# A change to a kernel

A Trainium2 kernel in Tile. Each change is traced through the code before it is run; then its result is given, and at the end why.

## The inputs

From the reference program:

~~~python
D_MODEL = 1024
BATCH = 1
SEQ = 1024
DEPTH = 1
DEC_BATCH = 8
DEC_SEQ = 1
PAST_LEN = 2048
PAGE_SIZE = 128
N_MEM = 256
SB_HEADS = 8
SB_HEAD_DIM = 64
SB_WIDTH = SB_HEADS * SB_HEAD_DIM
SB_BIAS_INIT = -6.0
CONV_WIDTH = D_MODEL // 2
CONV_K = 3
XA_HEADS = 4
XA_HEAD_DIM = D_MODEL // 8
XA_WIDTH = XA_HEADS * XA_HEAD_DIM
D_FF = 4 * D_MODEL
Q_BLOCK = 128
N_BRANCH = 3
RMS_EPS = 1e-6
IN_COLS = 3 * SB_WIDTH + 3 * CONV_WIDTH + XA_WIDTH
IN_SPLITS = tuple(np.cumsum([SB_WIDTH, SB_WIDTH, SB_WIDTH, CONV_WIDTH, CONV_WIDTH, CONV_WIDTH])[:].tolist())
kernel_name = 'stickbreak_shortconv_memxattn_hybrid_step'
_drawn_inputs = setup_inputs
def setup_inputs(seed: int = 0) -> dict:
    key = jax.random.key(seed)
    ks = jax.random.split(key, 32)
    n_pages = PAST_LEN // PAGE_SIZE
    n_phys = (DEC_BATCH * n_pages * 5) // 4
    nrm = lambda k, shp, s: jax.random.normal(k, shp, jnp.float32) * s
    gain = lambda k: 1.0 + nrm(k, (DEPTH, D_MODEL), 0.05)
    page_table = jax.random.permutation(ks[7], n_phys)[:DEC_BATCH * n_pages].reshape(DEC_BATCH, n_pages).astype(jnp.int32)
    return {
        'x_prompt': nrm(ks[0], (BATCH, SEQ, D_MODEL), 1.0),
        'x_sample': nrm(ks[1], (DEC_BATCH, DEC_SEQ, D_MODEL), 1.0),
        'mem_prompt': nrm(ks[2], (BATCH, N_MEM, D_MODEL), 1.0),
        'cache_k_pages': nrm(ks[3], (DEPTH, n_phys, PAGE_SIZE, SB_HEADS, SB_HEAD_DIM), 1.0),
        'cache_v_pages': nrm(ks[4], (DEPTH, n_phys, PAGE_SIZE, SB_HEADS, SB_HEAD_DIM), 1.0),
        'page_table': page_table,
        'cache_mem_k': nrm(ks[5], (DEPTH, DEC_BATCH, N_MEM, XA_HEADS, XA_HEAD_DIM), 1.0),
        'cache_mem_v': nrm(ks[6], (DEPTH, DEC_BATCH, N_MEM, XA_HEADS, XA_HEAD_DIM), 1.0),
        'state_conv': nrm(ks[8], (DEPTH, DEC_BATCH, CONV_K - 1, CONV_WIDTH), 1.0),
        'g_mix_pre': gain(ks[9]),
        'w_in': nrm(ks[10], (DEPTH, D_MODEL, IN_COLS), D_MODEL ** -0.5),
        'b_sb': SB_BIAS_INIT + nrm(ks[25], (DEPTH, SB_HEADS), 0.1),
        'w_conv': nrm(ks[11], (DEPTH, CONV_K, CONV_WIDTH), CONV_K ** -0.5),
        'g_mem': gain(ks[12]),
        'w_mem_kv': nrm(ks[13], (DEPTH, D_MODEL, 2 * XA_WIDTH), D_MODEL ** -0.5),
        'w_gate': nrm(ks[14], (DEPTH, D_MODEL, N_BRANCH * D_MODEL), D_MODEL ** -0.5),
        'b_gate': nrm(ks[15], (DEPTH, N_BRANCH * D_MODEL), 0.1),
        'w_sb_o': nrm(ks[16], (DEPTH, SB_WIDTH, D_MODEL), SB_WIDTH ** -0.5),
        'w_conv_o': nrm(ks[17], (DEPTH, CONV_WIDTH, D_MODEL), CONV_WIDTH ** -0.5),
        'w_xa_o': nrm(ks[18], (DEPTH, XA_WIDTH, D_MODEL), XA_WIDTH ** -0.5),
        'w_o': nrm(ks[19], (DEPTH, D_MODEL, D_MODEL), D_MODEL ** -0.5),
        'g_mix_post': gain(ks[20]),
        'g_ffn_pre': gain(ks[21]),
        'w_up': nrm(ks[22], (DEPTH, D_MODEL, D_FF), D_MODEL ** -0.5),
        'w_down': nrm(ks[23], (DEPTH, D_FF, D_MODEL), D_FF ** -0.5),
        'g_ffn_post': gain(ks[24]),
    }
def setup_inputs(seed=0):
    import zlib
    import numpy as np
    out = dict(_drawn_inputs(seed))
    spreads = {}
    factors = {'b_sb': 8.0}
    for name, (base, spread) in spreads.items():
        noise = np.random.default_rng([zlib.crc32(name.encode()), seed]).standard_normal(out[name].shape)
        drawn = base * np.exp(spread * noise) if base else spread * noise
        out[name] = __import__('jax').numpy.asarray(drawn.astype(out[name].dtype))
    for name, factor in factors.items():
        out[name] = (out[name] * factor).astype(out[name].dtype)
    return out
~~~

## The kernel

This version passes the check below. Parts that the changes do not touch are left out, as marked.

~~~python
import heapq
from contextlib import ExitStack
import concourse.bass as bass
import concourse.tile as tile
from concourse import mybir
from concourse.masks import make_identity
F32 = mybir.dt.float32
F32R = mybir.dt.float32r
BF16 = mybir.dt.bfloat16
I32 = mybir.dt.int32
AF = mybir.ActivationFunctionType
ALU = mybir.AluOpType
AX = mybir.AxisListType
PSUM = bass.MemoryType.PSUM
DRAM = bass.MemoryType.DRAM
P = 128
D = 1024
KT = D // P
S = 1024
NB = 8
NT = S + NB
CHUNKS = ((0, 384), (384, 384), (768, 264))
# ... lines 23 to 25 left out
NMEM = 256
NPG = 16
EPS = 1e-6
XSC = 128.0 ** -0.5
NEG = -2.0 ** 100
G_POST, G_PRE, G_FFN, B_GATE, W_CONV, G_MIX, G_MEM = 0, 8, 16, 24, 48, 60, 68
def body(ctx, tc, I, O):
# ... lines 33 to 40 left out
    cmv = I["cache_mem_v"][0].rearrange("b (t p) h d -> b p t (h d)", p=P)
# ... lines 42 to 57 left out
    def pool(stack, name, bufs=1, **kw):
        return stack.enter_context(tc.tile_pool(name=name, bufs=bufs, reuse_waits="tile", **kw))
    nc.scalar.preload_act_table_set("natural_log_exp_and_others")
    dram = ctx.enter_context(tc.tile_pool(name="dram", bufs=1, space=DRAM))
# ... lines 62 to 64 left out
    qscr = dram.tile([2, NB, 512], F32, name="qscr")
    dscr = dram.tile([2, NB, 512], F32, name="dscr")
# ... lines 67 to 70 left out
    mkscr = dram.tile([4, P, 2, NMEM], F32, name="mkscr")
    mvscr = dram.tile([4, P, 2, 2, P], F32, name="mvscr")
    const = ctx.enter_context(tc.tile_pool(name="const", bufs=1))
    act = ctx.enter_context(tc.tile_pool(name="act", bufs=1))
    wp = ctx.enter_context(tc.tile_pool(name="wp", bufs=2))
# ... lines 76 to 83 left out
    ones_r = const.tile([P, P], F32R, name="ones_r")
    nc.vector.memset(ones_r.bitcast(F32), 1.0)
# ... lines 86 to 92 left out
    ptab = const.tile([1, NB * NPG], I32, name="ptab")
    def tok_rows(p, s, t0, rows):
        return p[t0:t0 + rows] if t0 < S else s[t0 - S:t0 - S + rows]
    def split(hi, lo, src, scale=None):
        if scale is None:
            nc.scalar.copy(out=hi, in_=src)
            nc.vector.tensor_tensor(out=lo, in0=src, in1=hi.bitcast(F32), op=ALU.subtract)
        else:
            nc.scalar.mul(out=hi, in_=src, mul=scale)
            nc.vector.scalar_tensor_tensor(out=lo, in0=src, scalar=scale, in1=hi.bitcast(F32),
                                           op0=ALU.mult, op1=ALU.subtract)
    def weights(src, pl=None, tag="w"):
        pl = pl or wp
        kt, n = src.shape[1], src.shape[2]
        assert kt * n == 1024
        raw = pl.tile([P, kt, n], F32, name=tag + "r")
        hi = pl.tile([P, kt, n], F32R, name=tag + "h")
        lo = pl.tile([P, kt, n], F32R, name=tag + "l")
        nc.sync.dma_start(out=raw, in_=src)
        split(hi, lo, raw)
        return hi, lo
    def wview(w, c0, n, k0=0, k1=None):
        return w.rearrange("(k p) n -> p k n", p=P)[:, k0:k1, c0:c0 + n]
# ... lines 116 to 122 left out
    def newton(r, v, t):
        nc.vector.tensor_tensor(out=t, in0=r, in1=r, op=ALU.mult)
        nc.vector.tensor_tensor(out=t, in0=t, in1=v, op=ALU.mult)
        nc.vector.tensor_scalar(out=t, in0=t, scalar1=-0.5, scalar2=1.5, op0=ALU.mult, op1=ALU.add)
        nc.vector.tensor_tensor(out=r, in0=r, in1=t, op=ALU.mult)
    class Stream:
        def __init__(self):
            self.t, self.seq, self.events, self.units, self.done = 0.0, 0, [], [], {"f"}
            self.cur = None
        def at(self, dt, fn):
# ... lines 133 to 142 stand in the diff
                    d = next(gen)
                except StopIteration:
                    return
                if isinstance(d, str):
                    self.when(d, step)
                else:
                    self.at(d, step)
            self.at(dt, step)
        def add(self, name, wfn, body):
            self.units.append((name, wfn, body))
        def _unit(self):
            if self.cur is None:
                if not self.units:
                    return None
                name, wfn, body = self.units.pop(0)
                wv = self.pre if self.pre is not None else wfn()
# ... lines 159 to 165 stand in the diff
        def _fire(self):
            while self.events and self.events[0][0] <= self.t:
                heapq.heappop(self.events)[2]()
        def run(self, stop=None):
            while True:
# ... lines 171 to 181 left out
                except StopIteration:
                    self.done.add(u[0])
                    self.cur = None
        def until(self, name):
            self.run(lambda: name in self.done)
    S_ = Stream()
    def cost(n):
        return 3 * n / 2.4
    def gemm(pp, xh, xl, evac, tag="g", order=range(NC)):
        def body(wv, nxt):
            nxt()
            for c in order:
                c0, cn = CHUNKS[c]
                ps = pp.tile([P, 512], F32, name=tag)[:, :cn]
# ... lines 196 to 206 stand in the diff
    pg = pool(pab, "ps_g", 2, space=PSUM)
    pf = ExitStack()
    sp_ = pool(pf, "fill", 6)
# ... lines 210 to 212 left out
    dp = pool(patt, "dec", 1)
    kvp = pool(patt, "kv", 3)
    z = dp.tile([P, NPG, NB * 8], F32, name="z")
    w = dp.tile([P, NPG, NB * 8], F32, name="w")
    xs = dp.tile([P, 2, NB * 4], F32, name="xs")
    xw = dp.tile([P, 2, NB * 4], F32, name="xw")
    def small(shape, dt=F32, name="sm"):
        return sp_.tile(shape, dt, name=name, tag="sm")
# ... lines 221 to 223 left out
    def norm_rows(src, rows):
        xt = np_.tile([P, D], F32, name="xt", bufs=6)
        nc.sync.dma_start(out=xt[:rows], in_=src)
        junk = np_.tile([P, D], F32, name="junk", bufs=1)
        ss = np_.tile([P, 3], F32, name="ss", bufs=6)[:rows]
        v, r, t = ss[:, 0:1], ss[:, 1:2], ss[:, 2:3]
        nc.scalar.activation(out=junk[:rows], in_=xt[:rows], func=AF.Square, accum_out=v)
        nc.vector.tensor_scalar(out=v, in0=v, scalar1=1.0 / D, scalar2=EPS, op0=ALU.mult, op1=ALU.add)
        nc.scalar.activation(out=r, in_=v, func=AF.Ln)
        nc.scalar.activation(out=r, in_=r, func=AF.Exp, scale=-0.5)
        newton(r, v, t)
        nc.vector.tensor_scalar(out=xt[:rows], in0=xt[:rows], scalar1=r, scalar2=None, op0=ALU.mult)
        return xt
    def norm_col(tiles, gcol, dh, dl, k):
# ... lines 238 to 245 left out
        nc.scalar.activation(out=dh[:, k], in_=zt[:, :n], func=AF.Copy, scale=g)
        nc.vector.scalar_tensor_tensor(out=dl[:, k], in0=zt[:, :n], scalar=g, in1=dh[:, k].bitcast(F32),
                                       op0=ALU.mult, op1=ALU.subtract)
# ... lines 249 to 258 left out
    nc.gpsimd.dma_start(out=ptab, in_=I["page_table"].rearrange("b n -> (b n)").unsqueeze(0))
# ... lines 260 to 262 left out
    memh = np1.tile([P, KT, NMEM], F32R, name="memh")
    meml = np1.tile([P, KT, NMEM], F32R, name="meml")
    for k in range(KT):
        norm_col(mem_rows, G_MEM, memh, meml, k)
    def norm_x():
        for c in (2, 0, 1):
# ... lines 269 to 273 left out
            S_.done.add(f"x{c}")
# ... lines 275 to 278 left out
        pt = p1.tile([P, 4, P], F32, name="f")
# ... lines 280 to 282 left out
    def mem_k(h):
        def body(wv, nxt):
            nxt()
            ps = pg.tile([P, 512], F32, name="g")[:, :NMEM]
            for k in range(KT):
                mm3(ps, wv[0][:, k], wv[1][:, k], memh[:, k], meml[:, k], k == 0, k == KT - 1)
                yield cost(NMEM)
            kf = np_.tile([P, NMEM], F32, name="mkf")
            nc.scalar.copy(out=kf, in_=ps)
# ... lines 292 to 297 stand in the diff
                    nc.tensor.transpose(out=pt[:, t], in_=kf[:, t * P:t * P + P], identity=ident)
                ko = np_.tile([P, 2, P], F32, name="mko")
                nc.vector.tensor_copy(out=ko, in_=pt[:, :2])
                nc.sync.dma_start(out=mk_prompt[:, h * P:(h + 1) * P].rearrange("(t p) d -> p t d", p=P), in_=ko)
            S_.at(1800, lambda: S_.when("f", late))
        return body
    mvps = {}
    def mem_v(hp, k0):
        def body(wv, nxt):
# ... lines 307 to 309 left out
            for k in range(4):
                for t in range(2):
                    ts = slice(t * P, t * P + P)
                    mm3(mvps[hp][t], memh[:, k0 + k, ts], meml[:, k0 + k, ts], wv[0][:, k], wv[1][:, k],
# ... lines 314 to 317 left out
            for t in range(2):
                vo = np_.tile([P, 256], F32, name="mvo")
                nc.scalar.copy(out=vo, in_=mvps[hp][t])
                nc.sync.dma_start(out=mv_prompt[t * P:t * P + P, hp * 256:hp * 256 + 256], in_=vo)
                mv = np_.tile([P, 2, 256], F32R, name="mv")
                split(mv[:, 0], mv[:, 1], vo)
                for i in range(2):
                    nc.sync.dma_start(out=mvscr[2 * hp:2 * hp + 2, :, i, t].rearrange("h p c -> p h c"),
# ... lines 326 to 331 stand in the diff
        nc.vector.tensor_copy(out=r, in_=pt[:NB, 0])
        nc.sync.dma_start(out=dst, in_=r)
    def qproj(pr):
        def ev(c, cs, ps):
            ts = slice(cs.start, min(cs.stop, S))
            n = ts.stop - ts.start
            qh, ql = small([P, 384], F32R, "qh")[:, :n], small([P, 384], F32R, "ql")[:, :n]
            split(qh, ql, ps[:, :n], 0.125)
            for i, t in enumerate((qh, ql)):
                nc.sync.dma_start(out=qhl[2 * pr:2 * pr + 2, i, :, ts], in_=t.bitcast(F32))
            if cs.stop > S:
                qd = small([P, NB], name="qd")
                nc.scalar.mul(out=qd, in_=ps[:, n:], mul=0.125)
                S_.at(2500, lambda: S_.when("f", lambda: rows_out(qd, qscr[0, :, P * pr:P * pr + P])))
        return gemm(pg, xh, xl, ev, order=(2, 0, 1))
    def kproj(pr):
        def ev(c, cs, ps):
            ts = slice(cs.start, min(cs.stop, S))
            n = ts.stop - ts.start
            kf = small([P, 384], name="kf")[:, :cs.stop - cs.start]
            nc.scalar.copy(out=kf, in_=ps)
            kh, kl = small([P, 384], F32R, "kh")[:, :n], small([P, 384], F32R, "kl")[:, :n]
# ... lines 354 to 359 stand in the diff
                for i, (o, rows) in enumerate(TILES[c]):
                    nc.tensor.transpose(out=pt[:rows, i], in_=kf[:, o:o + rows], identity=ident)
                m = n // P
                nc.vector.tensor_copy(out=ko[:, :m], in_=pt[:, :m])
                kc = slice(P * pr, P * pr + P)
                nc.sync.dma_start(out=k_prompt[ts, kc].rearrange("(t p) d -> p t d", p=P), in_=ko[:, :m])
                if m < len(TILES[c]):
                    nc.vector.tensor_copy(out=ko[:NB, m], in_=pt[:NB, m])
                    nc.sync.dma_start(out=k_sample[:, kc], in_=ko[:NB, m])
            S_.at(2500, lambda: S_.when("f", late))
        return gemm(pg, xh, xl, ev, order=(2, 0, 1))
    def vproj(half):
        cs = slice(half * 256, half * 256 + 256)
        def body(wv, nxt):
            wv, wb = wv
            nxt()
            ps = {}
            def acc(t, k0):
                c, o = t // 3, (t % 3) * P
                rows = P if t < 8 else NB
                wt = wb if k0 else wv
# ... lines 381 to 384 left out
            def ev(t):
                rows = P if t < 8 else NB
                vf = small([P, 256], name="vf")
                nc.scalar.copy(out=vf[:rows], in_=ps[t][:rows])
                nc.sync.dma_start(out=tok_rows(v_prompt, v_sample, t * P, rows)[:, cs], in_=vf[:rows])
                if t < 8:
                    vt = small([P, 384], F32R, name="vt").bitcast(F32)
                    vt = wk.tile([P, 2, 4, 64], F32R, name="vt", tag="th")
                    split(vt[:, :, 0:4:3], vt[:, :, 1:3], vf.rearrange("p (a e d) -> p a e d", e=2, d=64))
                    nc.sync.dma_start(out=vscr[4 * half:4 * half + 4, :, t].rearrange("h p c -> p h c"),
                                      in_=vt.bitcast(F32).rearrange("p a f d -> p (a f d)").rearrange("p (h c) -> p h c", h=4))
            for t in range(0, 8, 2):
                for i in (t, t + 1):
                    ps[i] = pg.tile([P, 512], F32, name="g")[:, :256]
                    yield from acc(i, 0)
                if t == 6:
                    ps[8] = p1.tile([P, 512], F32, name="f")[:, :256]
                    S_.done.discard("f")
                    yield from acc(8, 0)
                for i in (t, t + 1):
                    yield from acc(i, 4)
                    ev(i)
            yield from acc(8, 4)
            ev(8)
            S_.done.add("f")
        return body
    def gates(t):
        def ev(c, cs, ps):
            lg = small([P, 384], name="lg")[:, :cs.stop - cs.start]
            nc.scalar.activation(out=lg, in_=ps, func=AF.Identity, bias=vecs[:, B_GATE + t:B_GATE + t + 1])
            nc.sync.dma_start(out=lgscr[t][:, cs], in_=lg)
        return gemm(pg, xh, xl, ev)
    def xproj(h):
        def ev(c, cs, ps):
            ts = slice(cs.start, min(cs.stop, S))
            n = ts.stop - ts.start
            qh, ql = small([P, 384], F32R, "qh")[:, :n], small([P, 384], F32R, "ql")[:, :n]
            split(qh, ql, ps[:, :n])
            for i, t in enumerate((qh, ql)):
                nc.sync.dma_start(out=xqs[h, :, i, ts], in_=t.bitcast(F32))
            if cs.stop > S:
                qd = small([P, NB], name="qd")
                nc.scalar.copy(out=qd, in_=ps[:, n:])
                S_.at(2500, lambda: S_.when("f", lambda: rows_out(qd, qscr[1, :, P * h:P * h + P])))
        return gemm(pg, xh, xl, ev)
    def add_gemm(name, src, body):
        S_.add(name, lambda: weights(src), body)
    conv_t = {}
    def conv(f, part):
        def ev(c, cs, ps):
            if part == 0:
                if c == 0:
                    conv_t["cx"] = cp.tile([P, 2 + NT], F32, name="cx", bufs=1)
                    conv_t["cv"] = cp.tile([P, NT], F32, name="cv", bufs=1)
                    nc.gpsimd.memset(conv_t["cx"][:, 0:2], 0.0)
                nc.scalar.copy(out=conv_t["cx"][:, 2 + cs.start:2 + cs.stop], in_=ps)
                return
            cx, cv = conv_t["cx"], conv_t["cv"]
            if part == 1:
                o = cx[:, 2 + cs.start:2 + cs.stop]
                nc.vector.tensor_tensor(out=o, in0=ps, in1=o, op=ALU.mult)
# ... lines 446 to 448 left out
            nc.vector.tensor_tensor(out=cv[:, cs], in0=ps, in1=cv[:, cs], op=ALU.mult)
            if c == NC - 1:
                nc.sync.dma_start(out=yscr[4 + f], in_=cv)
        def taps(cx, cv):
            wc = [vecs[:, W_CONV + 4 * i + f:W_CONV + 4 * i + f + 1] for i in range(3)]
            o = cv[:, :S]
            nc.scalar.activation(out=o, in_=cx[:, 0:S], func=AF.Copy, scale=wc[0])
            for i in (1, 2):
                nc.vector.scalar_tensor_tensor(out=o, in0=cx[:, i:i + S], scalar=wc[i], in1=o,
                                               op0=ALU.mult, op1=ALU.add)
            o = cv[:, S:NT]
            sv = stT[:, f].rearrange("p (b i) -> p b i", i=2)
            nc.vector.tensor_scalar(out=o, in0=sv[:, :, 0], scalar1=wc[0], scalar2=None, op0=ALU.mult)
# ... lines 462 to 467 stand in the diff
                cn = small([10, P], name="cn")
                nc.vector.tensor_copy(out=cn, in_=pt[:10, 0])
                fs = slice(f * P, (f + 1) * P)
                nc.sync.dma_start(out=conv_prompt[:, fs], in_=cn[0:2])
                nc.sync.dma_start(out=conv_sample[:, 1, fs], in_=cn[2:10])
            S_.at(3000, lambda: S_.when("f", late))
        return gemm(pg, xh, xl, ev)
    def zblock(h, q, hk, hl, qi):
        L = P * (qi + 1)
        cuts = (0, L) if L <= 512 else (0, L // 2, L)
        bias = bsb[:, h:h + 1]
        a = wk.tile([P, 1024], F32, name="a")[:, :L]
        m = wk.tile([P, 1024], F32, name="m", bufs=4)[:, :L]
        d = wk.tile([P, 1024], F32, name="d", bufs=1)[:, :L]
        zs = []
        for k0, k1 in zip(cuts[:-1], cuts[1:]):
# ... lines 484 to 487 left out
            nc.tensor.matmul(out=zt[:, :kn - k0], lhsT=q, rhs=hl[:, k0:kn], start=False, stop=not diag)
# ... lines 489 to 493 left out
            nc.scalar.activation(out=a[:, k0:k1], in_=zz, func=AF.Abs, bias=bias)
            nc.scalar.activation(out=m[:, k0:k1], in_=zz, func=AF.Relu, bias=bias)
            zs.append((zz, k0, k1))
        nc.scalar.activation(out=a, in_=a, func=AF.Exp, scale=-1.0)
        nc.vector.tensor_scalar(out=d, in0=a, scalar1=1.0, scalar2=1.0, op0=ALU.add, op1=ALU.subtract)
        nc.gpsimd.tensor_tensor(out=d, in0=a, in1=d, op=ALU.subtract)
        nc.scalar.activation(out=a, in_=a, func=AF.Ln, bias=1.0)
# ... lines 501 to 503 left out
        for zz, k0, k1 in zs:
            nc.vector.scalar_tensor_tensor(out=m[:, k0:k1], in0=zz, scalar=bias, in1=m[:, k0:k1],
                                           op0=ALU.add, op1=ALU.subtract)
        nc.scalar.activation(out=m, in_=m, func=AF.Exp)
        return m
    ATT_NS = 74000.0
    LSUM = [(4 * qp + 3) * P for qp in range(4)]
    def attention():
        heads, hqs, ws = {}, {}, {}
        def load_k(h):
            hk = hd.tile([P, S], F32R, name="hk", bufs=1)
            hl = hd.tile([P, S], F32R, name="hl", bufs=1)
            for i, t in enumerate((hk, hl)):
                for j in range(2):
                    nc.sync.dma_start(out=t[64 * j:64 * j + 64].bitcast(F32), in_=khl[i, h])
            heads[h] = [hk, hl, None]
        def load_v(h):
            hv = hd.tile([P, 8, P], F32R, name="hv")
            nc.sync.dma_start(out=hv.bitcast(F32), in_=vscr[h])
            heads[h][2] = hv
        def load_q(p):
            h, qp = divmod(p, 4)
            hq = hd.tile([P, 256], F32R, name="hq", bufs=3)
            nc.sync.dma_start(out=hq.bitcast(F32), in_=qhl[h].rearrange("i d t -> (i d) t")[:, qp * 256:(qp + 1) * 256])
            hqs[p] = hq
        def qk(p, b):
            h, qp = divmod(p, 4)
            hk, hl, _ = heads[h]
            ws[p, b] = zblock(h, hqs[p][:, b * P:(b + 1) * P], hk, hl, 2 * qp + b)
# ... lines 533 to 536 left out
        def tr(p, r, av):
# ... lines 538 to 542 left out
            for j in range(2):
                for b in range(2):
                    if j0 + j <= 2 * qp + b:
                        nc.tensor.transpose(out=pt[:, j, b * P:(b + 1) * P],
                                            in_=ws[p, b][:, (j0 + j) * P:(j0 + j + 1) * P], identity=ident)
# ... lines 548 to 554 stand in the diff
            e = h % 2
            own = slice(64 * e, 64 * e + 64)
            oth = slice(64 - 64 * e, 128 - 64 * e)
            hv = heads[h][2]
            if r == 0:
                av[0] = p1.tile([P, 512], F32, name="av")[:, :256]
            th, tl = av[1 + r]
            for j in range(2):
                nc.tensor.matmul(out=av[0], lhsT=hv[:, 2 * r + j], rhs=th[:, j], start=(r + j == 0), stop=False)
                nc.tensor.matmul(out=av[0], lhsT=hv[:, 2 * r + j], rhs=tl[:, j], start=False, stop=(r == qp and j == 1))
                S_.t += 218
            if r == qp:
                tmp = wk.tile([P, 256], F32, name="yt2")
                nc.scalar.copy(out=tmp[own], in_=av[0][oth])
                nc.vector.tensor_tensor(out=tmp[own], in0=av[0][own], in1=tmp[own], op=ALU.add)
# ... lines 570 to 581 left out
        for p in range(32):
# ... lines 583 to 588 left out
            R = qp + 1
            nxt = LSUM[(qp + 1) % 4] / sum(LSUM)
            W = ATT_NS * (0.6 * nxt + 0.4 * R / 10)
            evs = []
            if p < 31:
                evs += [(0.0, qk, (p + 1, 0)), (0.42 * W, qk, (p + 1, 1))]
            else:
                W *= 0.5
# ... lines 597 to 603 stand in the diff
                yield max(0.0, t0 + t - S_.t)
                fn(*args)
            yield max(0.0, t0 + W - S_.t)
        S_.done.add("att")
    def xattn():
        for h in range(4):
            yield f"x{h}p"
            yield 5000
            mk = cp.tile([P, 2, NMEM], F32R, name="mk", bufs=1)
            mv = cp.tile([P, 2, 2, P], F32R, name="mv", bufs=1)
# ... lines 614 to 620 stand in the diff
                sc = p1.tile([P, 2, 256], F32, name="f")
                for j in range(2):
                    qs = slice(j * P, (j + 1) * P)
# ... lines 624 to 636 stand in the diff
                yield "f"
                pt = p1.tile([P, 2, 256], F32, name="f")
                for t in range(2):
                    for j in range(2):
                        nc.tensor.transpose(out=pt[:, t, j * P:(j + 1) * P], in_=pr[:, j, t * P:(t + 1) * P],
                                            identity=ident)
# ... lines 643 to 649 stand in the diff
                for t in range(2):
# ... lines 651 to 657 stand in the diff
    z4 = z.rearrange("p g (b h) -> p g b h", h=8)
    w4 = w.rearrange("p g (b h) -> p g b h", h=8)
# ... lines 660 to 666 stand in the diff
        t = kv_tile().rearrange("p (g c) -> p g c", g=2)
        with ExitStack() as order:
            if gathers:
                order.enter_context(tc.issue_after(gathers[-1].ins))
            for j in range(2):
                i = b * NPG + u * 2 + j
                v = nc.values_load(ptab[0:1, i:i + 1], engines=[nc.sync.engine], min_val=0, max_val=n_phys - 1)
                last = nc.sync.dma_start(out=t[:, j], in_=cache[bass.ds(v, 1)].rearrange("o p d -> (o p) d"))
# ... lines 675 to 687 stand in the diff
        nc.sync.dma_start(out=dscr[i, b:b + 1], in_=row)
    def dec_out(i, kt0):
        yd = kv_tile("yd")[:NB, :512]
        nc.sync.dma_start(out=yd, in_=dscr[i])
        yield 8000
        yield "f"
        pt = p1.tile([P, 4, P], F32, name="f")
        for f in range(4):
            nc.tensor.transpose(out=pt[:, f, :NB], in_=yd[:, f * P:(f + 1) * P], identity=ident[:NB, :NB])
            S_.t += 60
        yt = dp.tile([P, 4, NB], F32, name="yt")
        nc.vector.tensor_copy(out=yt, in_=pt[:, :, :NB])
        nc.sync.dma_start(out=yscr[kt0:kt0 + 4, :, S:NT].rearrange("k p t -> p k t"), in_=yt)
    def decode():
        yield "q3"
        yield 8000
        for b in range(NB):
            with low():
                qb = dp.tile([P, 512], F32, name="qb")
                nc.sync.dma_start(out=qb, in_=qscr[0, b].partition_broadcast(P))
            for u in range(8):
                with low():
                    t = pages(k_pages, b, u)
                    eng = nc.gpsimd if u % 4 == 3 else nc.vector
                    eng.tensor_tensor(out=t, in0=t, in1=qb.unsqueeze(1).to_broadcast([P, 2, 512]), op=ALU.mult)
                    nc.vector.tensor_reduce(out=z4[:, 2 * u:2 * u + 2, b, :],
                                            in_=t.rearrange("p g (h d) -> p g h d", d=64), axis=AX.X, op=ALU.add)
                yield KN_NS
        yield "x3p"
        for b in range(NB):
            with low():
                t = kv_tile().rearrange("p (t c) -> p t c", t=2)
                nc.sync.dma_start(out=t, in_=cmk[b])
                qb = dp.tile([P, 512], F32, name="qb")
                nc.sync.dma_start(out=qb, in_=qscr[1, b].partition_broadcast(P))
                nc.vector.tensor_tensor(out=t, in0=t, in1=qb.unsqueeze(1).to_broadcast([P, 2, 512]), op=ALU.mult)
                nc.vector.tensor_reduce(out=xs4[:, :, b, :], in_=t.rearrange("p t (h d) -> p t h d", d=P),
                                        axis=AX.X, op=ALU.add)
            yield KN_NS
        yield 4000
        zf = z.rearrange("p g (b h) -> p (g b) h", h=8)
        nc.vector.tensor_tensor(out=zf, in0=zf, in1=bsb.unsqueeze(1).to_broadcast([P, NPG * NB, 8]), op=ALU.add)
        zz = z.rearrange("p g c -> p (g c)")
        wf = w.rearrange("p g c -> p (g c)")
# ... lines 732 to 738 stand in the diff
            nc.vector.tensor_scalar(out=d, in0=a, scalar1=1.0, scalar2=1.0, op0=ALU.add, op1=ALU.subtract)
            nc.vector.tensor_tensor(out=d, in0=a, in1=d, op=ALU.subtract)
            nc.vector.tensor_tensor(out=m, in0=m, in1=d, op=ALU.add)
            nc.scalar.activation(out=a, in_=a, func=AF.Ln, bias=1.0)
# ... lines 743 to 745 left out
        for g0 in (12, 8, 4, 0):
# ... lines 747 to 751 left out
            st = dp.tile([P, 512], F32, name="st", tag="da", bufs=2)[:64]
            pr = pt[:64].rearrange("p g t -> p (g t)")
            nc.vector.tensor_tensor_scan(out=st[:, ::-1], data0=pr[:, ::-1], data1=zero[:64].to_broadcast([64, 512]),
# ... lines 755 to 762 left out
            gs = slice(g0, g0 + 4)
            nc.vector.tensor_tensor(out=w[:, gs], in0=z[:, gs], in1=pt[:, :4], op=ALU.subtract)
            nc.scalar.activation(out=w[:, gs], in_=w[:, gs], func=AF.Exp)
            yield 4000
        yield "f"
        pt = p1.tile([P, 4, P], F32, name="f")
# ... lines 769 to 771 left out
        mx = dp.tile([32, 2], F32, name="dmx")
        sm = mx[:, 1:2]
# ... lines 774 to 780 stand in the diff
        yield 8000
        yield "f"
        pt = p1.tile([P, 4, P], F32, name="f")
        for t in range(2):
# ... lines 785 to 801 stand in the diff
                    wv = w4[:, 2 * u:2 * u + 2, b, :].unsqueeze(3).to_broadcast([P, 2, 8, 64])
                    tv = t.rearrange("p g (h d) -> p g h d", d=64)
                    nc.vector.tensor_tensor(out=tv, in0=tv, in1=wv, op=ALU.mult)
                    if u == 0:
                        nc.gpsimd.tensor_tensor(out=acc, in0=t[:, 0], in1=t[:, 1], op=ALU.add)
                    else:
                        nc.gpsimd.tensor_tensor(out=t[:, 0], in0=t[:, 0], in1=t[:, 1], op=ALU.add)
# ... lines 809 to 817 stand in the diff
        add_gemm(f"mk{h}", wview(w_mkv, h * P, P), mem_k(h))
    for hp in range(2):
        for k0 in (0, 4):
            add_gemm(f"mv{hp}{k0}", wview(w_mkv, 512 + hp * 256, 256, k0, k0 + 4), mem_v(hp, k0))
    S_.spawn(norm_x())
# ... lines 823 to 826 left out
    cp = pool(patt, "pb_br", 2)
# ... lines 828 to 840 left out
    for f in range(4):
        for i, c0 in enumerate((2048, 2560, 1536)):
            add_gemm(f"c{f}{i}", wview(w_in, c0 + f * P, P), conv(f, i))
    for t in range(24):
        add_gemm(f"gate{t}", wview(w_gate, t * P, P), gates(t))
    S_.spawn(attention())
    S_.spawn(xattn())
    S_.spawn(decode())
# ... lines 849 to 852 left out
    def chunk_rstd(pl, pp, acc):
        n = acc.shape[1]
        sh = pl.tile([P, 384], F32R, name="sh", bufs=1)[:, :n]
        sl = pl.tile([P, 384], F32R, name="sl", bufs=1)[:, :n]
        split(sh, sl, acc)
        yield 2500
        ps = pp.tile([P, 512], F32, name="st", bufs=1)[:, :n]
        nc.tensor.matmul(out=ps, lhsT=ones_r, rhs=sh, start=True, stop=False)
        nc.tensor.matmul(out=ps, lhsT=ones_r, rhs=sl, start=False, stop=True)
# ... lines 862 to 865 left out
        nc.scalar.activation(out=r, in_=ps, func=AF.Ln, scale=1.0 / D, bias=eps)
        nc.vector.tensor_scalar(out=v, in0=ps, scalar1=1.0 / D, scalar2=EPS, op0=ALU.mult, op1=ALU.add)
        nc.scalar.activation(out=r, in_=r, func=AF.Exp, scale=-0.5)
        newton(r, v, t)
        return r
    def add_square(pl, acc, src, first, eng):
        if first:
            nc.scalar.activation(out=acc, in_=src, func=AF.Square)
        else:
            sq = pl.tile([P, 384], F32, name="sq")[:, :acc.shape[1]]
            nc.scalar.activation(out=sq, in_=src, func=AF.Square)
            eng.tensor_tensor(out=acc, in0=acc, in1=sq, op=ALU.add)
    mh, ml = act_tiles()
    with ExitStack() as pc:
# ... lines 880 to 885 left out
        def load_lg(bi, n):
            br = (1, 2, 0)[bi]
            lg = ck.tile([P, NT], F32, name="lg", bufs=3)
# ... lines 889 to 892 left out
        def load_ys(bi):
            br = (1, 2, 0)[bi]
            yss[bi] = []
            for k in range(4):
# ... lines 897 to 900 left out
                split(yh, yl, yr)
                yss[bi].append((yh, yl))
        def merge(bi, n2):
            def body(wv, nxt):
# ... lines 905 to 908 left out
                wh, wl = wv
                ys = yss[bi]
                for n in (n2, n2 + 1):
# ... lines 912 to 917 left out
                    ns = slice((n % 2) * P, (n % 2) * P + P)
                    pss = [pm.tile([P, 512], F32, name="m")[:, :cn] for _, cn in CHUNKS]
                    idx = [(c, k) for k in range(4) for c in range(NC)] if n == 0 else \
                        [(c, k) for c in range(NC) for k in range(4)]
                    for c, k in idx:
                        c0, cn = CHUNKS[c]
                        cs = slice(c0, c0 + cn)
                        ps = pss[c]
                        mm3(ps, wh[:, k, ns], wl[:, k, ns], ys[k][0][:, cs], ys[k][1][:, cs], k == 0, k == 3)
                        yield cost(cn)
                        if k < 3:
                            continue
                        if bi == 0:
                            nc.vector.tensor_tensor(out=macc[:, n, cs], in0=ps, in1=lg[:, cs], op=ALU.mult)
# ... lines 932 to 942 left out
    hh, hl = act_tiles()
# ... lines 944 to 949 left out
    wop = tc.tile_pool(name="pd_wo", bufs=KT, reuse_waits="tile", side="right")
    wop = pwo.enter_context(wop)
    wo = {}
    def load_wo(n):
        raw = wp.tile([P, KT, P], F32, name="wr")
        hi = wop.tile([P, KT, P], F32R, name="woh")
        lo = wop.tile([P, KT, P], F32R, name="wol")
# ... lines 957 to 959 left out
    def oproj(c, n):
        c0, cn = CHUNKS[c]
        def body(wv, nxt):
            if n == 0:
                mos[c] = (ck.tile([P, KT, 384], F32, name="mo")[:, :, :cn],
                          ck.tile([P, 384], F32, name="acc")[:, :cn])
# ... lines 966 to 970 left out
            mo, acc = mos[c]
# ... lines 972 to 982 left out
    def post(c):
        c0, cn = CHUNKS[c]
        mo, acc = mos[c]
# ... lines 986 to 992 left out
        acc = ck.tile([P, 384], F32, name="acc")[:, :cn]
# ... lines 994 to 1018 left out
    fr = tc.tile_pool(name="pe_r", bufs=1, reuse_waits="tile", side="right")
# ... lines 1020 to 1051 left out
    def wdown(f, pl=None):
        src = w_down[f * P:(f + 1) * P].unsqueeze(1)
# ... lines 1054 to 1056 left out
    def down(f0, wds, n, c):
        c0, cn = CHUNKS[c]
        cs = slice(c0, c0 + cn)
        ns = slice(n * P, n * P + P)
        ps = pw.tile([P, 512], F32, name="w")[:, :cn]
        for k, (wh, wl) in enumerate(wds):
# ... lines 1063 to 1080 left out
    def finish(c):
        c0, cn = CHUNKS[c]
# ... lines 1083 to 1092 left out
        for i, (o, rows) in enumerate(TILES[c]):
            yo = ys[:, i * D:(i + 1) * D] if (i + 1) * D <= KT * cn else wdp.tile([P, D], F32, name="dr")
# ... lines 1095 to 1132 left out
def kernel(**inputs):
# ... lines 1134 to 1137 left out
    arrays, I, O = {}, {}, []
    for name in _INS:
        a = np.ascontiguousarray(inputs[name])
        arrays[f"in_{name}"] = a
        I[name] = nc.dram_tensor(f"in_{name}", a.shape, mybir.dt.from_np(a.dtype), kind="ExternalInput").ap()
# ... lines 1143 to 1149 left out
~~~

## The check

Each version is built for the chip and then run in the instruction-level simulator with its race detector on. The run must end, and the outputs must be finite and agree with the reference within bounds. A version can fail by a data race, a semaphore race, a deadlock, NaN or inf, wrong values, a read of memory that it has not written, or a refusal by the build. The simulator fills memory that was never written with NaN and refuses most reads of bytes that still belong to an earlier tile. Tile gives a tile its slot at its first write; tiles of one tag take their slots in the order in which the code first writes them, while other ready work may be reordered; a deadlock over slots is found when the kernel is built. The race detector takes semaphore waits and drains, with what follows from them, as order. Queue order serves between TensorE's matmuls and transposes, except in the row-tile case below; on another engine it does not order a compute instruction's write after an earlier compute instruction's read, whatever the distance. It also counts as data races, when nothing orders them, two engines on one PSUM bank and 32-partition quadrant, reads included; two matmuls from different row tiles of one tiling mode into one bank and quadrant; and two Pool instructions in which different Q7 cores both read or both write the same 16 partitions, the cores being counted from each operand's start partition. A wait on an engine's compute instruction covers its earlier compute instructions. Most reads of SBUF or PSUM bytes last written under another tensor's name are refused, padding included.

## Change 1, to the kernel above

~~~diff
--- before.py
+++ after.py
@@ -133,10 +133,12 @@
             heapq.heappush(self.events, (self.t + dt, self.seq, fn))
             self.seq += 1
         def when(self, name, fn):
-            if name in self.done:
+            if name in self.done and (name != "f" or self.t >= self.f_next):
+                if name == "f":
+                    self.f_next = self.t + 4000
                 fn()
             else:
-                self.at(1000, lambda: self.when(name, fn))
+                self.at(500, lambda: self.when(name, fn))
         def spawn(self, gen, dt=0.0):
             def step():
                 try:
@@ -159,7 +161,7 @@
                 self.pre = None
                 self.cur = (name, body(wv, self._next))
             return self.cur
-        pre = None
+        pre, f_next = None, 0.0
         def _next(self):
             if self.units and self.pre is None and self.units[0][1] is not None:
                 self.pre = self.units[0][1]()
@@ -196,11 +198,19 @@
                 for k in range(KT):
                     mm3(ps, wv[0][:, k], wv[1][:, k], xh[c][:, k], xl[c][:, k], k == 0, k == KT - 1)
                     yield cost(cn)
-                evac(c, slice(c0, c0 + cn), ps)
+                with high():
+                    evac(c, slice(c0, c0 + cn), ps)
         return body
-    LOW = 40000
+    LOW, HIGH = 40000, 4000
     def low():
         return tc.high_priority(offset=-LOW)
+    def high():
+        return tc.high_priority(offset=HIGH)
+    def highp(fn):
+        def g():
+            with high():
+                fn()
+        return g
     pe_order = ctx.enter_context(tc.manual_schedule(engines={nc.tensor.engine}))
     xh, xl = act_tiles()
     pab = ExitStack()
@@ -292,6 +302,7 @@
             mk = np_.tile([P, 2, NMEM], F32R, name="mk")
             split(mk[:, 0], mk[:, 1], kf)
             nc.sync.dma_start(out=mkscr[h], in_=mk.bitcast(F32))
+            @highp
             def late():
                 pt = p1.tile([P, 4, P], F32, name="f")
                 for t in range(2):
@@ -326,6 +337,9 @@
                                       in_=mv[:, i].bitcast(F32).rearrange("p (h c) -> p h c", h=2))
         return body
     def rows_out(src, dst):
+        with high():
+            rows_out_(src, dst)
+    def rows_out_(src, dst):
         pt = p1.tile([P, 4, P], F32, name="f")
         nc.tensor.transpose(out=pt[:NB, 0], in_=src, identity=ident)
         r = small([NB, P], name="ro")
@@ -354,6 +368,7 @@
             split(kh, kl, kf[:, :n])
             for i, t in enumerate((kh, kl)):
                 nc.sync.dma_start(out=khl[i, 2 * pr:2 * pr + 2, :, ts], in_=t.bitcast(F32))
+            @highp
             def late():
                 pt = p1.tile([P, 4, P], F32, name="f")
                 ko = small([P, 3, P], name="ko")
@@ -462,6 +477,7 @@
             nc.vector.scalar_tensor_tensor(out=o, in0=sv[:, :, 1], scalar=wc[1], in1=o, op0=ALU.mult, op1=ALU.add)
             nc.vector.scalar_tensor_tensor(out=o, in0=cx[:, 2 + S:2 + NT], scalar=wc[2], in1=o,
                                            op0=ALU.mult, op1=ALU.add)
+            @highp
             def late():
                 pt = p1.tile([P, 4, P], F32, name="f")
                 nc.tensor.transpose(out=pt[:10, 0], in_=cx[:, S:2 + NT], identity=ident)
@@ -548,7 +564,8 @@
                         S_.t += 109
             th = wk.tile([P, 2, 256], F32R, name="th")
             tl = wk.tile([P, 2, 256], F32R, name="tl")
-            split(th, tl, pt)
+            with high():
+                split(th, tl, pt)
             av.append((th, tl))
         def pv(p, r, av):
             h, qp = divmod(p, 4)
@@ -597,7 +614,7 @@
             av = [None]
             for r in range(R):
                 t0 = (r + 0.1) / R * W
-                evs += [(t0, tr, (p, r, av)), (t0 + max(1800.0, min(3500.0, 0.6 * W / R)), pv, (p, r, av))]
+                evs += [(t0, tr, (p, r, av)), (t0 + max(2200.0, min(5500.0, 0.75 * W / R)), pv, (p, r, av))]
             evs.sort(key=lambda e: e[0])
             t0 = S_.t
             for t, fn, args in evs:
@@ -614,7 +631,7 @@
             nc.sync.dma_start(out=mk.bitcast(F32), in_=mkscr[h])
             nc.sync.dma_start(out=mv.bitcast(F32), in_=mvscr[h])
             for q0 in range(0, S, 256):
-                xq = cp.tile([P, 2, 256], F32R, name="xq")
+                xq = cp.tile([P, 2, 256], F32R, name="xq", bufs=1)
                 nc.sync.dma_start(out=xq.bitcast(F32), in_=xqs[h][:, :, q0:q0 + 256])
                 yield XA_NS
                 yield "f"
@@ -624,13 +641,14 @@
                     mm3(sc[:, j], xq[:, 0, qs], xq[:, 1, qs], mk[:, 0], mk[:, 1], True, True)
                     S_.t += cost(256)
                 mx = cp.tile([P, 2], F32, name="mx")
-                nc.vector.tensor_reduce(out=mx, in_=sc, axis=AX.X, op=ALU.max)
-                nc.vector.tensor_scalar(out=mx, in0=mx, scalar1=-XSC, scalar2=None, op0=ALU.mult)
                 sm = cp.tile([P, 2], F32, name="sm")
                 pr = cp.tile([P, 2, 256], F32, name="pr", bufs=1)
-                for j in range(2):
-                    nc.scalar.activation(out=pr[:, j], in_=sc[:, j], func=AF.Exp, scale=XSC, bias=mx[:, j:j + 1],
-                                         accum_out=sm[:, j:j + 1])
+                with high():
+                    nc.vector.tensor_reduce(out=mx, in_=sc, axis=AX.X, op=ALU.max)
+                    nc.vector.tensor_scalar(out=mx, in0=mx, scalar1=-XSC, scalar2=None, op0=ALU.mult)
+                    for j in range(2):
+                        nc.scalar.activation(out=pr[:, j], in_=sc[:, j], func=AF.Exp, scale=XSC, bias=mx[:, j:j + 1],
+                                             accum_out=sm[:, j:j + 1])
                 nc.vector.reciprocal(out=sm, in_=sm)
                 nc.vector.tensor_tensor(out=pr, in0=pr, in1=sm.unsqueeze(2).to_broadcast([P, 2, 256]), op=ALU.mult)
                 yield XA_NS
@@ -643,7 +661,8 @@
                         S_.t += 109
                 th = wk.tile([P, 2, 256], F32R, name="xth", tag="th")
                 tl = wk.tile([P, 2, 256], F32R, name="xtl", tag="tl")
-                split(th, tl, pt)
+                with high():
+                    split(th, tl, pt)
                 yield XA_NS
                 yield "f"
                 av = p1.tile([P, 512], F32, name="f")[:, :256]
@@ -651,7 +670,8 @@
                     mm3(av, mv[:, 0, t], mv[:, 1, t], th[:, t], tl[:, t], t == 0, t == 1)
                     S_.t += cost(256)
                 yo = cp.tile([P, 256], F32, name="yo", bufs=1)
-                nc.scalar.copy(out=yo, in_=av)
+                with high():
+                    nc.scalar.copy(out=yo, in_=av)
                 nc.sync.dma_start(out=yscr[8 + h][:, q0:q0 + 256], in_=yo)
         S_.done.add("xa")
     XA_NS = 7500.0
@@ -660,7 +680,7 @@
     xs4 = xs.rearrange("p t (b h) -> p t b h", h=4)
     xw4 = xw.rearrange("p t (b h) -> p t b h", h=4)
     gathers = []
-    KN_NS, VN_NS = 3700.0, 3000.0
+    KN_NS, VN_NS, DS_NS = 3700.0, 3200.0, 20000.0
     def kv_tile(name="kv"):
         return kvp.tile([P, 1024], F32, name=name, tag="kv")
     def pages(cache, b, u):
@@ -675,13 +695,16 @@
         gathers.append(last)
         return t
     def dec_sum(i, b, acc):
-        hi = kvp.tile([P, 1024], F32R, name="hl", tag="kv")
-        split(hi[:, :512], hi[:, 512:], acc)
-        yield 9000
+        yield DS_NS
+        hi = dp.tile([P, 512], F32R, name="dh", tag="da", bufs=2)
+        lo = dp.tile([P, 512], F32R, name="dl", tag="da", bufs=2)
+        with high():
+            split(hi, lo, acc)
+        yield 4000
         yield "f"
         ps = p1.tile([P, 512], F32, name="f")[:1]
-        nc.tensor.matmul(out=ps, lhsT=ones_r[:, 0:1], rhs=hi[:, :512], start=True, stop=False)
-        nc.tensor.matmul(out=ps, lhsT=ones_r[:, 0:1], rhs=hi[:, 512:], start=False, stop=True)
+        nc.tensor.matmul(out=ps, lhsT=ones_r[:, 0:1], rhs=hi, start=True, stop=False)
+        nc.tensor.matmul(out=ps, lhsT=ones_r[:, 0:1], rhs=lo, start=False, stop=True)
         S_.t += 430
         row = dp.tile([P, 512], F32, name="row", tag="qb")[:1]
         nc.scalar.copy(out=row, in_=ps)
@@ -732,7 +755,7 @@
         for i in (1, 0):
             zh, m = zz[:, i * 512:(i + 1) * 512], wf[:, i * 512:(i + 1) * 512]
             a = dp.tile([P, 512], F32, name="da", bufs=2)
-            d = dp.tile([P, 512], F32, name="dd")
+            d = dp.tile([P, 512], F32, name="dd", tag="va", bufs=3)
             nc.scalar.activation(out=a, in_=zh, func=AF.Abs)
             nc.scalar.activation(out=a, in_=a, func=AF.Exp, scale=-1.0)
             nc.vector.tensor_scalar(out=m, in0=zh, scalar1=0.0, scalar2=None, op0=ALU.max)
@@ -774,7 +797,7 @@
         mx = mx[:, 0:1]
         nc.vector.tensor_reduce(out=mx, in_=sv, axis=AX.X, op=ALU.max)
         nc.vector.tensor_scalar(out=mx, in0=mx, scalar1=-XSC, scalar2=None, op0=ALU.mult)
-        pr = dp.tile([P, 512], F32, name="va")[:32, :NMEM]
+        pr = dp.tile([P, 512], F32, name="va", bufs=3)[:32, :NMEM]
         nc.scalar.activation(out=pr, in_=sv, func=AF.Exp, scale=XSC, bias=mx, accum_out=sm)
         nc.vector.reciprocal(out=sm, in_=sm)
         nc.vector.tensor_scalar(out=pr, in0=pr, scalar1=sm, scalar2=None, op0=ALU.mult)
@@ -785,17 +808,7 @@
             nc.tensor.transpose(out=pt[:, t, :32], in_=pr[:, t * P:(t + 1) * P], identity=ident[:32, :32])
         nc.vector.tensor_copy(out=xw, in_=pt[:, :2, :32])
         for b in range(NB):
-            with low():
-                t = kv_tile().rearrange("p (t c) -> p t c", t=2)
-                nc.sync.dma_start(out=t, in_=cmv[b])
-                tv = t.rearrange("p t (h d) -> p t h d", d=P)
-                wv = xw4[:, :, b, :].unsqueeze(3).to_broadcast([P, 2, 4, P])
-                nc.vector.tensor_tensor(out=tv, in0=tv, in1=wv, op=ALU.mult)
-                nc.gpsimd.tensor_tensor(out=t[:, 0], in0=t[:, 0], in1=t[:, 1], op=ALU.add)
-            S_.spawn(dec_sum(1, b, t[:, 0]), 3000)
-            yield VN_NS
-        for b in range(NB):
-            acc = dp.tile([P, 512], F32, name="va")
+            acc = dp.tile([P, 512], F32, name="va", bufs=3)
             for u in range(8):
                 with low():
                     t = pages(v_pages, b, u)
@@ -809,9 +822,18 @@
                         nc.gpsimd.tensor_tensor(out=acc, in0=acc, in1=t[:, 0], op=ALU.add)
                 yield VN_NS
             S_.spawn(dec_sum(0, b, acc))
-            if b == 1:
-                S_.spawn(dec_out(1, 8))
-        yield 16000
+            accx = dp.tile([P, 512], F32, name="va", bufs=3)
+            with low():
+                t = kv_tile().rearrange("p (t c) -> p t c", t=2)
+                nc.sync.dma_start(out=t, in_=cmv[b])
+                tv = t.rearrange("p t (h d) -> p t h d", d=P)
+                wv = xw4[:, :, b, :].unsqueeze(3).to_broadcast([P, 2, 4, P])
+                nc.vector.tensor_tensor(out=tv, in0=tv, in1=wv, op=ALU.mult)
+                nc.gpsimd.tensor_tensor(out=accx, in0=t[:, 0], in1=t[:, 1], op=ALU.add)
+            S_.spawn(dec_sum(1, b, accx), VN_NS)
+            yield VN_NS
+        yield DS_NS + 12000
+        yield from dec_out(1, 8)
         yield from dec_out(0, 0)
         S_.done.add("dec")
     for h in range(4):
~~~

### Trace

1. The hunks, in order.
 - `when`: grants of "f" are spaced 4000 apart through `f_next`, with a 500 poll.
 - `pre, f_next`: class defaults.
 - `high`/`highp`: priority wrappers on the gemm `evac`, mem_k late, `rows_out`, kproj late, conv late, the attention and xattn splits, and the xattn softmax and copy.
 - pv offset: 2200..5500, factor 0.75.
 - `xq`: bufs 2 to 1.
 - `DS_NS` added, `VN_NS` 3200.
 - `dec_sum`: sleeps first; `dh`/`dl` move from tag "kv" to tag "da", bufs=2.
 - `dd`: now in tag "va", bufs=3. `pr` and `acc` are also "va" with bufs=3.
 - Memory V loop folded into the page V loop, with `accx`. `dec_out(1, 8)` moved to the end.

2. `when`. `f_next` starts at 0.0 as a class attribute and the first grant makes it an instance attribute. Other names are granted as before, because `name != "f"` is true for them; their poll is 500 too. Granting does not remove "f"; only vproj discards it and adds it back. A refused caller requeues at +500, so time must move for it to be granted; it moves with unit costs. How `run` advances when no unit is left is in left-out lines.

3. Priority wrappers. Does any `with high()` span a yield and leak priority into other work? In `gemm` it wraps only `evac`; in `tr`, xattn and `dec_sum` it closes before the next yield. `rows_out_` is defined before any lambda calls it, and `highp` before mem_k, kproj and conv. A priority does not remove a data dependency, and tiles of one tag keep their written order.

4. Slower "f" and tag "sm". kproj keeps `kf` until `late` transposes it, in the pool `fill` with 6 slots. Chunks end every 8*480 = 3840 ns, or 8*330 = 2640 for the 264-column one, so three lates arrive per 10560 ns while grants need at least 12000. Could pending `kf` tiles fill the six slots while an evacuation ahead of the transposes in PE order waits? Over four consecutive kproj units (42 us) twelve lates arrive and about nine or ten are granted, leaving two or three `kf` pending beyond the normal one. One new `kf` plus `kh` and `kl` still fits, and `kh`/`kl` go free after their DMAs. `pg` has two slots, giving PE one more chunk before it blocks. The unit order is left out, so the count is not exact; the printed rates do not reach six.

5. pv timing. `LSUM` = 384, 896, 1408, 1920, sum 4608. W/R is 11594, 9743, 9127 and 3885 for qp 0..3. The delays are 5500, 5500, 5500 and 2914, each below W/R, so pv r precedes tr r+1. For p = 31, W halves to 7770, W/R = 1942, and the delay is 2200. Now tr 1 (2137) comes before pv 0 (2394), so `th` 0 is still live when `th` 1 is written. Even with one slot, split 1 would wait on pv 0, and pv 0 on PE waits for split 0 and earlier transposes, not for split 1. No PE instruction ahead of pv 0 reads `th` 1, so no cycle. The tuple (th, tl) is appended to `av` by r and read as `av[1 + r]`, so pv 0 still gets its own pair.

6. `xq` with one slot. The next `xq` load follows the score matmuls of the last one in program order, and nothing later reads the old one. The load waits for the PE release. Ordered.

7. xattn softmax. `sm` and `pr` are now requested before `mx` is written; slots come at first write, and all three writers precede their readers. `sc` is written by PE and read by VectorE then ScalarE, whose same-bank accesses Tile serialises.

8. Space. `dd` (2 KiB) plus one `va` (2 KiB) become three `va` (6 KiB): +2 KiB per partition. `xq` is 2*256*4 = 2 KiB and loses one buffer: -2 KiB. `dh`/`dl` are 512*4 = 2 KiB each in the existing two "da" slots. Net zero.

9. "va" over three slots. First writes: d, d, pr, acc0, accx0, acc1, accx1. One batch takes 8*3200+3200 = 28800 ns. acc0 is read by its split at +20000 and accx0 by its own at +23200. acc1 takes the third slot once `pr` is transposed; accx1 comes at +28800 and finds acc0's split already traced. These readers are ScalarE and VectorE work that waits on no later `va`. It closes for b = 0, 3 and 7 alike, as the period is constant. `accx` is written whole by the Pool add before its split.

10. "da" over two slots. dec_sum(0,b) writes dh, dl at +20000 and asks for "f" at +24000 (A). dec_sum(1,b) writes its pair at +23200 and asks at +27200. The second split is traced before the first matmul, so it waits for the release by that matmul. PE is under `manual_schedule`, so trace order rules. If the first matmul is traced first, all proceeds. Could the second be granted "f" first? That would be a cycle: matmul 1 waits split 1, which waits matmul 0 behind it. It needs the first refused through A+3200, that is a foreign grant between about A-800 and A, or two foreign grants, and then an unlucky 500 phase. xattn asks about every 8 us and conv lates are rare. The window is narrow, but it comes up eight times and its phase depends on left-out costs. Not closed by a line, only unlikely; there is no printed trip where it is shown to occur.

11. `dec_sum` operands. `split` writes `hi`, then `lo` from `acc` and `hi.bitcast(F32)`; both matmuls take F32R on both sides, M=1, N=512 fp32 = 2048 bytes, one bank. start and stop are right. The values match the old halves. The "da" tile `st` is finished well before.

12. `dec_out`. The last dec_sum(1,7) matmul is at about +27200 plus the wait for "f"; `dec_out(1, 8)` is reached at 3200+32000 = +35200. That leaves 8000 ns, two grants, for the `dscr` row to be traced first. All sixteen rows are then written. The `i` argument picks `dscr[1]` for memory attention and tiles 8..11, and `dscr[0]` for 0..3, as before. `yd` reuses a kv slot whose page tile has been consumed.

13. Memory V arithmetic. The product is weighted, t[:,0]+t[:,1] goes to accx; Pool reads and writes the same partitions at the same start. Both inputs are SBUF, legal. `xw` is written by the copy before the loop.

14. Weighing. Space balances, values are unchanged, and every new tile has a writer first. The riskiest new access is the second `dh`/`dl` pair in the two "da" slots; its safety rests on the 3200 stagger (`S_.spawn(dec_sum(1, b, accx), VN_NS)`) keeping the matmuls in order. Should it go wrong, the build would find a deadlock. The likelier forecast is a pass.

Verdict before the run: it passes the check (chance of passing: 69 in 100).

### Result

The version passed the check.

## Why change 1 passed

A near version deadlocked:

~~~text
DeadlockException: Deadlock detected!
Tile kv_8818 (needed by I-8819, InstDMACopy from kernel.py::812) is waiting for a slot of tag 'kv' (without tag= or offset=, a tile's tag is its name) of pool 'kv' (bufs=3); all of that tag's slots are held by kv_8704, kv_8749, kv_8789.
Tile hv_10671 (needed by I-10672, InstDMACopy from kernel.py::538) is waiting for a slot of tag 'hv' (without tag= or offset=, a tile's tag is its name) of pool 'pb_hd' (bufs=2); all of that tag's slots are held by hv_8114, hv_9142.
[cut]
~~~

From that version to this one (the hunks that bear on the fault; 2 others are left out):

~~~diff
--- before.py
+++ after.py
@@ -697,12 +697,13 @@
     def dec_sum(i, b, acc):
         yield DS_NS
-        hi = kvp.tile([P, 1024], F32R, name="hl", tag="kv")
+        hi = dp.tile([P, 512], F32R, name="dh", tag="da", bufs=2)
+        lo = dp.tile([P, 512], F32R, name="dl", tag="da", bufs=2)
         with high():
-            split(hi[:, :512], hi[:, 512:], acc)
+            split(hi, lo, acc)
         yield 4000
         yield "f"
         ps = p1.tile([P, 512], F32, name="f")[:1]
-        nc.tensor.matmul(out=ps, lhsT=ones_r[:, 0:1], rhs=hi[:, :512], start=True, stop=False)
-        nc.tensor.matmul(out=ps, lhsT=ones_r[:, 0:1], rhs=hi[:, 512:], start=False, stop=True)
+        nc.tensor.matmul(out=ps, lhsT=ones_r[:, 0:1], rhs=hi, start=True, stop=False)
+        nc.tensor.matmul(out=ps, lhsT=ones_r[:, 0:1], rhs=lo, start=False, stop=True)
         S_.t += 430
         row = dp.tile([P, 512], F32, name="row", tag="qb")[:1]
@@ -808,15 +809,5 @@
         nc.vector.tensor_copy(out=xw, in_=pt[:, :2, :32])
         for b in range(NB):
-            with low():
-                t = kv_tile().rearrange("p (t c) -> p t c", t=2)
-                nc.sync.dma_start(out=t, in_=cmv[b])
-                tv = t.rearrange("p t (h d) -> p t h d", d=P)
-                wv = xw4[:, :, b, :].unsqueeze(3).to_broadcast([P, 2, 4, P])
-                nc.vector.tensor_tensor(out=tv, in0=tv, in1=wv, op=ALU.mult)
-                nc.gpsimd.tensor_tensor(out=t[:, 0], in0=t[:, 0], in1=t[:, 1], op=ALU.add)
-            S_.spawn(dec_sum(1, b, t[:, 0]), 3000)
-            yield VN_NS
-        for b in range(NB):
-            acc = dp.tile([P, 512], F32, name="va", bufs=2)
+            acc = dp.tile([P, 512], F32, name="va", bufs=3)
             for u in range(8):
                 with low():
@@ -832,7 +823,16 @@
                 yield VN_NS
             S_.spawn(dec_sum(0, b, acc))
-            if b == 1:
-                S_.spawn(dec_out(1, 8))
-        yield 16000
+            accx = dp.tile([P, 512], F32, name="va", bufs=3)
+            with low():
+                t = kv_tile().rearrange("p (t c) -> p t c", t=2)
+                nc.sync.dma_start(out=t, in_=cmv[b])
+                tv = t.rearrange("p t (h d) -> p t h d", d=P)
+                wv = xw4[:, :, b, :].unsqueeze(3).to_broadcast([P, 2, 4, P])
+                nc.vector.tensor_tensor(out=tv, in0=tv, in1=wv, op=ALU.mult)
+                nc.gpsimd.tensor_tensor(out=accx, in0=t[:, 0], in1=t[:, 1], op=ALU.add)
+            S_.spawn(dec_sum(1, b, accx), VN_NS)
+            yield VN_NS
+        yield DS_NS + 12000
+        yield from dec_out(1, 8)
         yield from dec_out(0, 0)
         S_.done.add("dec")
~~~

The tightest place is slot life around the decode sums. In the near version each memory tile `t` in tag 'kv' (three slots) stayed live until `split` read `t[:, 0]`, 3000 + 20000 = 23000 after its trip. The loop advances by 3200, so the fourth `t` asks for a slot at 9600. The split that would free the first writes `hi`, itself tag "kv" and first written after that fourth tile in code order. Each waits on the other.

The message shows this: kv_8818 waits behind kv_8704, kv_8749 and kv_8789. By the hunk header, kernel.py::812 is `nc.sync.dma_start(out=t, in_=cmv[b])`. The hv wait is likely a consequence.

Here `nc.gpsimd.tensor_tensor(out=accx, in0=t[:, 0], in1=t[:, 1], op=ALU.add)` ends each kv tile's life inside its trip, and `dh`/`dl` are in "da". The long wait moves to "va". From `acc`'s spawn, the splits come at 20000 and 23200, the next `acc` at 3200 and the next `accx` at 28800. Live tiles peak at three, exactly `bufs=3`. The rule, slots in first-write order with deadlock found at build, comes from the stated check.

On a chip. No chip run of this version is shown, and a pass in the simulator leaves that open.

The trace in hindsight. The forecast was right. Step 9 decided it: its 20000, 23200 and 28800 recount correctly. The trace never followed the 'kv' life that `accx` ends, so the main risk was only partly closed. Step 4 is false: "three lates arrive per 10560 ns"; 3840 + 3840 + 2640 = 10320. Its "still fits" is not shown: three pending beyond the normal one, plus `kf`, `kh`, `kl`, makes seven against six, and `ko`, also tag "sm", is omitted. Its unit order is left out. Step 10's doubt, grant order for the "da" pairs, hung on left-out costs; the result settles it for this build, as it does step 4's. The recounts in steps 8 and 12 hold, and so does step 5's, except that its 11594 is 11593 (74000 * 0.156667), which changes nothing.

To carry over. When a consumer of pooled tiles is delayed, compare that delay with slots times the producer's period, and check whether the consumer itself needs a later slot of the same tag.
